# A change to a kernel

A Trainium2 kernel in raw Bass. Each change is traced through the code before it is run; then its result is given, and at the end why.

## The inputs

From the reference program:

~~~python
D_MODEL = 1024
BATCH = 1
SEQ = 256
DEPTH = 1
GRID_W = 64
CTX_LEN = 256
N_MIXERS = 2
A_HEADS = 4
A_DK = 128
A_DV = 256
N_DIR = 2
CHUNK = 64
D_FF = 2816
EPS = 1e-6
A_PROJ = 2 * A_HEADS * A_DK + A_HEADS * A_DV + D_MODEL + 2 * N_DIR * A_HEADS
N_A = sum(1 for i in range(DEPTH) if i % N_MIXERS == 0)
N_B = DEPTH - N_A
DEPTH_2 = 2
N_A_LAYERS = DEPTH_2 // 2
N_B_LAYERS = DEPTH_2 - N_A_LAYERS
N_SUBLAYERS = 3
GLA_HEADS = 4
GLA_DK = D_MODEL // 2 // GLA_HEADS
GLA_DV = D_MODEL // GLA_HEADS
GLA_GATE_RANK = 16
GLA_TAU = 16.0
GLA_CHUNK = 64
MLA_HEADS = 8
QK_NOPE = 128
QK_ROPE = 64
V_HEAD = 128
KV_LORA = 256
Q_LORA = 384
ROPE_THETA = 10000.0
Q_BLOCK = 128
MAX_POS_OFFSET = 1024
_drawn_inputs = setup_inputs
def setup_inputs(seed=0):
    out = dict(first_inputs(seed))
    for name, value in second_inputs(seed + 1).items():
        if name != "x":
            out[name + "_2"] = value
    return out
def setup_inputs(seed=0):
    import zlib
    import numpy as np
    out = dict(_drawn_inputs(seed))
    spreads = {}
    factors = {'g_ffn': 3.145,
     'a_head_gain': 5.197,
     'f_b_conv': 8.0,
     'kv_cond_b_2': 8.0,
     'mla_g_q_2': 3.983}
    for name, (base, spread) in spreads.items():
        noise = np.random.default_rng([zlib.crc32(name.encode()), seed]).standard_normal(out[name].shape)
        drawn = base * np.exp(spread * noise) if base else spread * noise
        out[name] = __import__('jax').numpy.asarray(drawn.astype(out[name].dtype))
    for name, factor in factors.items():
        out[name] = (out[name] * factor).astype(out[name].dtype)
    return out
~~~

## The kernel

This version passes the check below. Parts that the changes do not touch are left out, as marked.

~~~python
import concourse.bass as bass
from concourse import mybir
from contextlib import ExitStack
import numpy as np
D, SEQ, FF = 1024, 256, 2816
P = 128
DT = D // P
FT = FF // P
HEADS, DK, DV, CHUNK = 4, 128, 256, 64
MLA_HEADS, ROPE, Q_LORA = 8, 64, 384
EPS = 1e-6
TILES = 16
# ... lines 13 to 26 left out
FIRST_MODS = 16
# ... lines 28 to 54 left out
def build(nc, w_stream, m_stream, w_gup, xT, ctxT, c_cols, c_row, c2_row, cols_d, const_d,
# ... lines 56 to 58 left out
    LN_EXP = "natural_log_exp_and_others"
    ctx = ExitStack()
    with ctx:
        def sb(name, shape, dt=f32):
            return ctx.enter_context(nc.sbuf_tensor(name, shape, dt))
        sems = {}
        def sem(name):
            if name not in sems:
                sems[name] = ctx.enter_context(nc.semaphore(name))
            return sems[name]
# ... lines 69 to 75 left out
        hhi, hlo = hh[:, :, 0], hh[:, :, 1]
        con = sb("con", [P, N_CONST])
        cb = sb("cb", [P, D])
        T = sb("T", [P, 4, SEQ])
# ... lines 80 to 83 left out
        rd = sb("rd", [P, 2, SEQ])
        lnt = sb("lnt", [P, SEQ])
        rstd = sb("rstd", [P, 2, SEQ])
        junk = rstd[:].rearrange("p a b -> p (a b)")
# ... lines 88 to 94 stand in the diff
        rr = sb("rr", [P, len(ROW_NORMS)])
        cols = sb("cols", [P, N_COLS])
        mod = sb("mod", [P, N_MOD])
        modc = sb("modc", [P, FIRST_MODS])
        ccol = sb("ccol", [P, DT, 2])
        scol = sb("scol", [P, DT, 2])
        coef = sb("coef", [P, 16, DT])
        eps = sb("eps", [P, 1])
        def at(name, kb, shape, dt=f32):
            return nc.alloc_sbuf_tensor_at(name, shape, dt, offset=base + int(kb * 1024))
# ... lines 105 to 110 left out
        gfin = at("gfin", 0, [P, D])
        GU = at("GU", 0, [P, 2, 2, SEQ])
        XN = at("XN", 4, [P, D])
# ... lines 114 to 126 stand in the diff
        LB = at("LB", 12, [P, HEADS, SEQ])
        EB = at("EB", 16, [P, HEADS, SEQ])
        EN = at("EN", 20, [P, HEADS, SEQ])
        GV = at("GV", 24, [P, 2, D])
        SR = at("SR", 32, [P, DT, SEQ])
        GKU = at("GKU", 40, [P, HEADS, SEQ])
# ... lines 133 to 161 left out
        banks = ctx.enter_context(nc.psum_tensor("bank", [P, 8, 512], f32))
        bank = [banks[:, b] for b in range(8)]
        block = ctx.enter_context(nc.Block())
        def col(name, j=0, n=None):
            a, w = COL[name]
            return cols[:, a + j:a + j + (n or 1)]
# ... lines 168 to 170 left out
        ident, ones = cst("ident"), cst("ones")
# ... lines 172 to 191 left out
        def act_split(act, c):
            if c >= N_CHUNKS:
                return
            act.wait_ge(s_raw[c % RAW_SLOTS], 16 * (c // RAW_SLOTS + 1))
            if c >= HI_SLOTS:
                act.wait_ge(s_pe, c - HI_SLOTS + 1)
            nc.scalar.activation(w_hi(c, 0, CW), raw[:, c % RAW_SLOTS], ACT.Copy).then_inc(s_hi, 1)
        def dve_split(dve, c):
# ... lines 200 to 203 left out
            nc.vector.tensor_tensor(w_lo(c, 0, CW), raw[:, c % RAW_SLOTS], w_hi(c, 0, CW).bitcast(f32),
                                    ALU.subtract).then_inc(s_lo, 1)
        def mm(out, lhsT, rhs, start):
            return nc.tensor.matmul(out, lhsT, rhs, start=start, stop=True, skip_group_check=True)
# ... lines 208 to 227 left out
        s_h = sem("input_tile_split")
        s_hhi = sem("input_tile_rounded")
        def pe_pair(pe, c, bk, hi=hhi, lo=hlo, last=True, wait=None, between=None):
            pe.wait_ge(s_lo, c + 1)
            for m in range(2):
                if m and between:
                    between()
                for k in range(DT):
                    if m == 0 and wait is not None:
                        pe.wait_ge(s_h, wait + k + 1)
                    ins = mm3(bank[bk][:, m * SEQ:(m + 1) * SEQ], c, m * DT + k, hi[:, k], lo[:, k], k == 0)
            if last:
                ins.then_inc(s_pe, 1)
        def pe_first_chunks(pe, u0, parts):
            for k in range(DT):
                pe.wait_ge(s_h, u0 + k + 1)
# ... lines 244 to 259 left out
            return bank[2 * t + h][:]
        def out_ready(stage, t, h):
            i = 2 * t + h
# ... lines 263 to 271 stand in the diff
        TAIL = [(i, n) for i in range(4) for n in range(2)]
        HEAD_TAIL = [(0, 0), (1, 0), (2, 0), (0, 1), (1, 1), (2, 1), (3, 0), (3, 1)]
        def pe_out_last(pe, c0, k0, hi, lo, order=TAIL, first=lambda: None, second=lambda: None, mid=None):
            for i, n in order:
# ... lines 276 to 280 left out
                for g in range(2):
                    if (i, n, g) == (3, 1, 1) and mid is not None:
                        mid()
                    k = k0 + 2 * n + g
                    ins = mm3w(out_bank(t, h), c0 + n, g * D + h * 512, tok(hi, k, t), tok(lo, k, t), False)
                if i == 3:
                    ins.then_inc(s_pe, 1)
# ... lines 288 to 295 stand in the diff
            if table:
                act.preload_act_table_set(LN_EXP)
            for j in range(NORMS[n]):
                if wait is not None:
                    act.wait_ge(*wait(j))
                if n and j == 0:
                    act.wait_ge(s_stat, n)
                nc.scalar.activation(sq(n)[:, j], src(j), ACT.Square).then_inc(s_sq, 1)
        def pe_stat(pe, n):
            before = sum(NORMS[:n])
            if n:
                pe.wait_ge(s_ln, n)
            for j in range(NORMS[n]):
                pe.wait_ge(s_sq, before + j + 1)
                ins = mm(bank[7][:, (n % 2) * SEQ:(n % 2 + 1) * SEQ], ones, sq(n)[:, j], j == 0)
            ins.then_inc(s_stat, 1)
        def act_rstd(act, n, dim):
            act.wait_ge(s_stat, n + 1)
            if n:
                act.wait_ge(s_rstd, n)
            nc.scalar.activation(lnt[:], bank[7][:, (n % 2) * SEQ:(n % 2 + 1) * SEQ], ACT.Ln, bias=eps[:, 0:1],
                                 scale=1.0 / dim).then_inc(s_ln, 1)
            act.wait_ge(s_ln, n + 1)
            nc.scalar.activation(rstd[:, n % 2], lnt[:], ACT.Exp, scale=-0.5).then_inc(s_rstd, 1)
        def rs(n):
            return rstd[:, n % 2]
        s_vstep = sem("vector_step")
        vsteps = [0]
        def link(dve, ins):
            vsteps[0] += 1
            ins.then_inc(s_vstep, 1)
            dve.wait_ge(s_vstep, vsteps[0])
        s_astep = sem("scalar_step")
        asteps = [0]
        def alink(act, ins):
            asteps[0] += 1
            ins.then_inc(s_astep, 1)
            act.wait_ge(s_astep, asteps[0])
# ... lines 334 to 338 left out
        def dve_modulate(dve, n, A, sh, stage, src, hi=hhi, lo=hlo):
            u0 = U[stage]
            dve.wait_ge(s_rstd, n + 1)
            for j in range(DT + 1):
                if j < DT:
                    if u0 or j >= 3:
                        dve.wait_ge(s_h, u0 + max(j - 2, 0))
                    nc.vector.scalar_tensor_tensor(out=T[:, j % 3], in0=src[:, j], scalar=A(j), in1=rs(n),
                                                   op0=ALU.mult, op1=ALU.mult).then_inc(s_t, 1)
                if j:
                    k = j - 1
                    dve.wait_ge(s_hhi, u0 + k + 1)
                    nc.vector.scalar_tensor_tensor(out=lo[:, k], in0=T[:, k % 3], scalar=sh(k),
                                                   in1=hi[:, k].bitcast(f32), op0=ALU.add,
                                                   op1=ALU.subtract).then_inc(s_h, 1)
        def act_modulate(act, sh, stage, hi=hhi):
            t0 = MODULATED[stage]
            for j in range(DT):
                act.wait_ge(s_t, t0 + j + 1)
                nc.scalar.activation(hi[:, j], T[:, j % 3], ACT.Identity, bias=sh(j)).then_inc(s_hhi, 1)
        U, _n = {}, 0
# ... lines 360 to 398 left out
        def pe_pre(pe, pre, t, halves=(0, 1)):
            for half in halves:
                pe.wait_ge(s_xn, 4 * PRES.index(pre) + 2 * t + half + 1)
                for j in range(4 * half, 4 * half + 4):
# ... lines 403 to 406 left out
                    nc.tensor.transpose(turned(t, j), XN[:, j * P:(j + 1) * P], ident).then_inc(s_tpn, 1)
        def pe_turn_out(pe, t):
            for j in range(DT):
                if j % 4 == 0:
                    pe.wait_ge(s_xu, XU["f4"] + 2 * t + j // 4 + 1)
                nc.tensor.transpose(bank[(6, 4)[t] + j // 4][:, (j % 4) * P:(j % 4 + 1) * P],
                                    X[:, t, j * P:(j + 1) * P], ident).then_inc(s_tpn, 1)
# ... lines 414 to 416 left out
        def dve_half(dve, n):
# ... lines 418 to 422 left out
            nc.vector.tensor_scalar(uu[:, n:n + 1], ss[:, n, 0:1], 1.0 / D, EPS, ALU.mult, ALU.add).then_inc(s_uu, 1)
        def act_row_rstd(act, n, src, wait, out=False, between=None):
# ... lines 425 to 440 left out
            nc.scalar.activation(rr[:, n:n + 1], rl[:, n:n + 1], ACT.Exp, scale=-0.5).then_inc(s_rr, 1)
        def act_boundary(act, stage):
            pre = NEXT[stage]
            act.preload_act_table_set(LN_EXP)
            for t in range(2):
# ... lines 446 to 461 left out
                else:
                    act.wait_ge(s_tpn, turned_from(None) + 8 * t + 8)
                    nc.scalar.activation(OUT[:, 4:8, t * P:(t + 1) * P], four(bank[(7, 5)[t]][:]),
                                         ACT.Copy).then_inc(s_fo, 1)
# ... lines 466 to 469 left out
        def act_scaled(act, name, t, tiles):
# ... lines 471 to 473 left out
            for j in tiles:
                act.wait_ge(s_tpn, p0 + bank_turned(t, j))
                ins = nc.scalar.activation(TX[:, j], turned(t, j), ACT.Identity, bias=mod[:, m0 + j:m0 + j + 1],
                                           scale=coef[:, q, j:j + 1])
# ... lines 478 to 603 left out
        def dve_mod_unit(dve, u):
# ... lines 605 to 608 left out
            nc.vector.scalar_tensor_tensor(out=unit_row(u), in0=unit_row(u), scalar=1.0,
                                           in1=(cb if u < COND_UNITS else cb2)[:],
                                           op0=ALU.mult, op1=ALU.mult, accum_out=mod[:, a:a + 1]).then_inc(s_mused, 1)
        def mods(dve, n):
            for _ in range(n):
                dve_mod_unit(dve, units[0])
                units[0] += 1
        def dve_mod_bias(dve, a, b):
            dve.wait_ge(s_mused, b - FIRST_MODS)
            link(dve, nc.vector.tensor_tensor(mod[:, a:b], mod[:, a:b], cols[:, a:b], ALU.add))
# ... lines 619 to 622 left out
        def dve_gate_coef(dve, stage):
            if stage in PLAIN:
                a = 16 if stage == "lstm" else 40
                dve.wait_ge(s_mused, a + 8 - FIRST_MODS)
                nc.vector.tensor_tensor(mod[:, a:a + 8], mod[:, a:a + 8], cols[:, a:a + 8], ALU.add).then_inc(s_cgo, 1)
# ... lines 628 to 631 left out
            nc.vector.scalar_tensor_tensor(out=coef[:, POST_COEF[stage]], in0=mod[:, a:a + DT], scalar=w,
                                           in1=ng(layer, sub, 1), op0=ALU.mult, op1=ALU.mult).then_inc(s_cgo, 1)
        def dve_pre_coef(dve, pre):
            _, at_, q = PRE[pre]
            if pre == "f0":
                g = col("g_ffn", 0, 8)
            elif pre == "kv":
                g = col("kv_g", 0, DT)
            else:
                layer, sub = {"f1": (0, 0), "gla": (0, 1), "f2": (0, 2), "f3": (1, 0), "mla": (1, 1), "f4": (1, 2)}[pre]
                g = ng(layer, sub, 0)
            dve_coef_pre(dve, q, at_, g)
# ... lines 644 to 657 left out
        def pe_ffn(pe, f):
            c0, name = C_FFN[f], f"f{f}"
            pe.wait_ge(s_lo, c0 + 2)
            for t in range(2):
                for k in range(DT):
                    pe.wait_ge(s_h, second_ready(name, k) if t else first_ready(name, k))
# ... lines 664 to 699 left out
            if f == 3:
                pe.wait_ge(s_h, U["kv"] + 4)
# ... lines 702 to 726 left out
        def act_ffn(act, f, rows=lambda t: None, after=()):
# ... lines 728 to 730 left out
            nc.scalar.activation(TW[:, 0], bank[4][:], ACT.Copy).then_inc(s_ub, 1)
# ... lines 732 to 736 left out
            nc.scalar.activation(TW[:, 1], bank[5][:], ACT.Copy).then_inc(s_ub, 1)
# ... lines 738 to 744 left out
            for t in range(FT):
# ... lines 746 to 748 left out
                else:
# ... lines 750 to 753 left out
                    nc.scalar.activation(GU[:, t % 2], banks[:, b:b + 2, SEQ:], ACT.Copy).then_inc(s_part, 1)
                    act_split(act, c0 + t + 3)
                    act.wait_ge(s_add, ADDS * f + t - 1)
                if f == 0:
                    w = conv_columns(t)
                    nc.scalar.activation(CG, gate, ACT.Identity, bias=w[3], scale=w[1]).then_inc(s_cstep, 1)
# ... lines 760 to 763 left out
                nc.scalar.activation(hid_hi[:, t], T[:, t % 3], ACT.Copy).then_inc(s_hidhi, 1)
                rows(t)
            for d in range(FT // 2 - 1):
# ... lines 767 to 769 left out
                if d == 3 and f == 0:
                    act.wait_ge(s_gft, 1)
                    for h in range(2):
                        nc.scalar.activation(gfin[:, h * 512:(h + 1) * 512], bank[6 + h][:], ACT.Copy)\
# ... lines 774 to 780 stand in the diff
            c0, after = C_FFN[f], dict(after)
            def rest(t):
                dve.wait_ge(s_hidhi, FT * f + t + 1)
                nc.vector.tensor_tensor(hid_lo[:, t], T[:, t % 3], hid_hi[:, t].bitcast(f32),
                                        ALU.subtract).then_inc(s_hid, 1)
            for t in range(FT):
# ... lines 787 to 799 left out
                if f == 0:
# ... lines 801 to 804 left out
                    nc.vector.scalar_tensor_tensor(out=CG[:, 64:256], in0=gate[:, 0:192], scalar=w[0], in1=CG[:, 64:256],
                                                   op0=ALU.mult, op1=ALU.add).then_inc(s_cstep, 1)
                    dve.wait_ge(s_cstep, 2 * t + 2)
                    nc.vector.scalar_tensor_tensor(out=CG[:, 0:192], in0=gate[:, 64:256], scalar=w[2], in1=CG[:, 0:192],
                                                   op0=ALU.mult, op1=ALU.add).then_inc(s_conv, 1)
# ... lines 810 to 812 left out
                if t == 0:
                    dve.wait_ge(s_h, U["kv"] + 4 if f == 3 else U[f"f{f}"] + 11)
# ... lines 815 to 818 left out
                nc.vector.tensor_tensor(T[:, t % 3], SG[:, t % 3], value, ALU.mult).then_inc(s_prod, 1)
# ... lines 820 to 834 left out
        s_cb = sem("c_rows_silu")
        s_eps = sem("eps_set")
        s_qk, s_vb = sem("qk_bank_read"), sem("v_bank_read")
# ... lines 838 to 853 stand in the diff
            for k in range(DT):
                pe.wait_ge(s_lo, k + 1)
                for g in range(4):
                    mm(bank[g][:], c4[:, k], w_hi(k, g * 512, (g + 1) * 512), k == 0)
                    ins = mm(bank[g][:], c4[:, k], w_lo(k, g * 512, (g + 1) * 512), False)
# ... lines 859 to 883 left out
            for n, hi, lo in ((1, hhi, hlo), (0, chi, clo)):
                for k in range(DT):
                    if n == 0:
                        pe.wait_ge(s_h, U["ctx"] + k + 1)
# ... lines 888 to 902 left out
            def rows(h):
                if h:
                    pe.wait_ge(s_e, EXPS * h - 1)
                for d in range(2):
                    q = (d * 4 + h) * P
                    ins = mm(bank[2][:, d * SEQ:(d + 1) * SEQ], cst("sel")[0:36, q:q + P], mt[:], True)
                ins.then_inc(s_bc, 1)
            def scores(h):
                if h:
                    pe.wait_ge(s_p, 2 * h)
                for st in range(4):
# ... lines 914 to 955 stand in the diff
            rows(0)
            for st in range(4):
                ins = nc.tensor.transpose(bank[1][:, st * 36:(st + 1) * 36], ut[:, st * P:(st + 1) * P],
                                          ident[0:36, 0:36])
            for t in range(2):
                ins = nc.tensor.transpose(bank[1][:, (4 + t) * 36:(5 + t) * 36], th[:, t * P:(t + 1) * P],
                                          ident[0:36, 0:36])
            ins.then_inc(s_uT, 1)
# ... lines 964 to 1001 stand in the diff
            act.wait_ge(s_in[0], 16)
            nc.scalar.activation(scol[:], ccol[:], ACT.Silu).then_inc(s_scol, 1)
            act.wait_ge(s_scol, 1)
            act.wait_ge(s_eps, 1)
            for n in range(2):
                nc.scalar.activation(c4[:, :, 2 * n:2 * n + 1], scol[:, :, n:n + 1], ACT.Copy).then_inc(s_c4h, 1)
# ... lines 1008 to 1021 left out
            for g in range(4):
                nc.scalar.activation(mrow[:, g * 512:(g + 1) * 512], bank[g][0:4], ACT.Copy).then_inc(s_mrow, 1)
# ... lines 1024 to 1027 left out
            act_rstd(act, N_CTX, D)
            act_modulate(act, lambda j: modc[:, j:j + 1], "ctx", chi)
            act.wait_ge(s_xt, 1)
            for t in range(2):
                nc.scalar.activation(xrow(t, 1), out_bank(t, 1), ACT.Copy).then_inc(s_xc, 1)
# ... lines 1033 to 1039 stand in the diff
                    act_split(act, c + j + 2)
                if j == 6:
                    values_read(0)
                if j == 4:
                    act.wait_ge(s_gr, 1)
                    alink(act, nc.scalar.activation(ga[:], gf[:], ACT.Abs))
                    alink(act, nc.scalar.activation(ga[:], ga[:], ACT.Exp, scale=-1.0))
                    nc.scalar.activation(ga[:], ga[:], ACT.Ln, bias=1.0).then_inc(s_ga, 1)
                if j == 6:
                    act.wait_ge(s_gr, 2)
                    nc.scalar.activation(gb[:], ga[:], ACT.Exp, scale=-1.0).then_inc(s_ga, 1)
            def decay(h, d):
# ... lines 1052 to 1110 stand in the diff
        def dve_lstm(dve):
            c = C_LSTM
            nc.vector.memset(eps[:], EPS)
            nc.vector.memset(c4[:].bitcast(f32), 0.0).then_inc(s_eps, 1)
# ... lines 1115 to 1137 left out
            for j in range(2):
                dve.wait_ge(s_pe, c + j + 1)
                nc.vector.tensor_copy(flat(Q[:, 2 * j:2 * j + 2]), bank[4 + j][:]).then_inc(s_qk, 1)
            dve_modulate(dve, N_CTX, cq(0), lambda j: modc[:, j:j + 1], "ctx", XC, chi, clo)
            nc.vector.memset(gf[:], 0.0)
            dve.wait_ge(s_xt, 1)
            for t in range(2):
# ... lines 1145 to 1150 stand in the diff
            nc.vector.tensor_copy(gi[0:4], g_all[0:4])
            nc.vector.tensor_copy(two(gi[32:36]), two(g_all[32:36])[:, :, ::-1])
            nc.vector.tensor_copy(gf[0:4], g_all[64:68])
            nc.vector.tensor_copy(two(gf[32:36]), two(g_all[96:100])[:, :, ::-1]).then_inc(s_gr, 1)
            mods(dve, 2)
            for j in range(2):
                dve_split(dve, c + 3 + j + 2)
                dve.wait_ge(s_pe, c + 3 + j + 1)
                for n in range(2):
                    a = 2 + 2 * j + n
# ... lines 1161 to 1167 stand in the diff
            link(dve, nc.vector.tensor_tensor_scan(g_all[0:36], ones[0:36, 0:1].to_broadcast([36, 512]), gf[:], 0.0,
                                                   ALU.mult, ALU.add))
            link(dve, nc.vector.tensor_tensor(gi[:], gi[:], g_all[0:36], ALU.subtract))
            link(dve, nc.vector.tensor_tensor_scan(gf[:], gi[:], gi[:], 0.0, ALU.max, ALU.max))
            nc.vector.tensor_tensor(ga[:], gf[:], g_all[0:36], ALU.add).then_inc(s_gr, 1)
# ... lines 1173 to 1176 left out
            mods(dve, 2)
            dve_split(dve, c + 7)
            mods(dve, 2)
            dve_split(dve, c + 8)
            dve.wait_ge(s_ga, 2)
            nc.vector.tensor_copy(th[0:4], gb[0:4, SEQ:])
# ... lines 1183 to 1192 stand in the diff
            dve.wait_ge(s_uT, 1)
            nc.vector.tensor_copy(flat(uc[:]), bank[1][:, 0:216]).then_inc(s_uc, 1)
            mods(dve, 2)
            dve_split(dve, c + 10)
            dve.wait_ge(s_uc, 1)
            madd = cst("madd").rearrange("p (d s t) -> p d s t", d=2, s=2)
# ... lines 1199 to 1207 stand in the diff
                                                       in1=madd[:, d, st], op0=ALU.add, op1=ALU.add)\
                            .then_inc(s_arg, 1)
            def weighted(h):
                dve.wait_ge(s_s, h + 1)
                for n, d in enumerate((1, 0)):
                    dve.wait_ge(s_e, EXPS * h + 3 * (n + 1))
                    for b in range(2):
# ... lines 1215 to 1247 stand in the diff
            mods(dve, 2)
            dve_gate_coef(dve, "lstm")
# ... lines 1250 to 1283 stand in the diff
        def act_swiglu(act, f):
            stage = f"f{f}"
            def rows(t):
                if f == 3 and t == 1:
                    act.dma_start(CG.bitcast(i32), pos_d.partition_broadcast(P)).then_inc(s_pos, 16)
            act_ffn(act, f, rows, {7: lambda: act_cos_sin(act)} if f == 3 else ())
            act_boundary(act, stage)
        def bias(dve, stage):
# ... lines 1292 to 1324 left out
        def pe_gla(pe):
            c = C_GLA
            pe.wait_ge(s_lo, c + 2)
            for t in range(2):
                for k in range(DT):
                    pe.wait_ge(s_h, second_ready("gla", k) if t else first_ready("gla", k))
# ... lines 1331 to 1373 left out
            def updates(h):
# ... lines 1375 to 1377 left out
                for n in range(3):
                    half = slice(64 * (n % 2), 64 * (n % 2) + 64)
                    ins = mm(upd(n), kut[h % 2][half, n // 2], GV[half, n // 2, h * DV:(h + 1) * DV], n < 2)
                ins.then_inc(s_upd, 1)
            def output(h):
                pe.wait_ge(s_attr, h + 1)
                pe.wait_ge(s_st, 3 * h + 3)
                if h >= 2:
                    pe.wait_ge(s_y, 2 * HEADS + 2 * h - 2)
# ... lines 1387 to 1395 left out
            def out_chunk(j):
                pe.wait_ge(s_lo, c + 14 + j)
                pe.wait_ge(s_h, U["gla_y"] + 2 * j + 2)
                if j < 2:
                    pe_out_chunk(pe, c + 13 + j, 2 * j, hhi, hlo, j == 0)
# ... lines 1401 to 1426 left out
            pe.wait_ge(s_y, 4 * HEADS - 2)
# ... lines 1428 to 1430 left out
        flat = lambda x: x.rearrange("p a b -> p (a b)")
        def act_gla(act):
# ... lines 1433 to 1437 left out
            nc.scalar.activation(GV[:, 0, 0:512], bank[4][:], ACT.Copy).then_inc(s_gvb, 1)
            act_split(act, c + 3)
            act.wait_ge(s_pe, c + 2)
            nc.scalar.activation(GV[:, 1, 0:512], bank[5][:], ACT.Copy).then_inc(s_gvb, 1)
# ... lines 1442 to 1444 left out
            for h in range(HEADS):
                nc.scalar.activation(LA[:, h], bank[4 + h // 2][:, (h % 2) * SEQ:(h % 2 + 1) * SEQ], ACT.Identity,
                                     bias=col("b_gla", h)).then_inc(s_zr, 1)
# ... lines 1448 to 1450 left out
            nc.scalar.activation(LB[:], LB[:], ACT.Ln, bias=1.0).then_inc(s_gln, 1)
# ... lines 1452 to 1498 left out
        def dve_gla(dve):
# ... lines 1500 to 1560 left out
            def finish_head(h):
                dve.wait_ge(s_rstd, N_GHEAD + h + 1)
                dve.wait_ge(s_r, 4)
                dve.wait_ge(s_h, U["gla_y"] + 2 * h)
                for v in range(2):
                    ins = nc.vector.scalar_tensor_tensor(out=T[:, v], in0=gla_bank(h)[:, v * SEQ:(v + 1) * SEQ],
                                                         scalar=col("g_out", v), in1=rs(N_GHEAD + h),
                                                         op0=ALU.mult, op1=ALU.mult)
                link(dve, ins)
                for v in range(2):
                    nc.vector.tensor_tensor(T[:, v], T[:, v], SR[:, 2 * h + v], ALU.mult).then_inc(s_y, 1)
                for v in range(2):
                    j = 2 * h + v
                    dve.wait_ge(s_hhi, U["gla_y"] + j + 1)
                    nc.vector.tensor_tensor(hlo[:, j], T[:, v], hhi[:, j].bitcast(f32), ALU.subtract)\
                        .then_inc(s_h, 1)
# ... lines 1577 to 1611 left out
        def act_latent(act, l0, n, hi=lhi):
# ... lines 1613 to 1615 left out
        def dve_latent(dve, l0, n, norm, g, srcs, hi=lhi, lo=llo):
# ... lines 1617 to 1713 left out
        def dve_kv(dve):
# ... lines 1715 to 1727 left out
            for h in range(4):
                rows = slice(32 * h, 32 * h + 32)
# ... lines 1730 to 1801 left out
        def act_mla(act):
# ... lines 1803 to 1812 left out
            def exponentials(h):
                act.wait_ge(s_mxx, h + 1)
                for qb in range(2):
                    s = SC[:, h % 2, qb * P:qb * P + P * (qb + 1)]
                    ins = nc.scalar.activation(s, s, ACT.Exp, bias=mx[:, h % 2, qb:qb + 1],
                                               accum_out=sm[:, h % 2, qb:qb + 1])
# ... lines 1819 to 1834 left out
        def dve_mla(dve):
# ... lines 1836 to 1854 left out
            def rest_head(h):
                dve.wait_ge(s_hhi, U["mla_y"] + h + 1)
                nc.vector.tensor_tensor(hlo[:, h], mla_out(h), hhi[:, h].bitcast(f32), ALU.subtract).then_inc(s_h, 1)
# ... lines 1858 to 1922 left out
        def _(sp):
            sp.dma_start(ccol[:], c_cols).then_inc(s_in[0], 16)
            unit = [0]
            def rows(n):
                for u in range(unit[0], min(n, N_UNITS)):
                    if unit_ahead(u) is not None:
                        sp.wait_ge(s_mused, unit_ahead(u) + 1)
                    sp.dma_start(unit_row(u), m_stream[u]).then_inc(s_mod[unit_slot(u)], 16)
                    unit[0] = u + 1
# ... lines 1932 to 1987 left out
        at, w = CON[name]
# ... lines 1989 to 1999 left out
    for st in range(2):
# ... lines 2001 to 2009 left out
def kernel(**inputs):
# ... lines 2011 to 2018 left out
    for n, row in enumerate((0, 32, 64, 96)):
# ... lines 2020 to 2048 left out
    rows = np.concatenate([w_mod[:, FIRST_MODS * P:].T, v["cond_w_2"][0].T, v["kv_cond_w_2"].T, v["cond_w_2"][1].T])
# ... lines 2050 to 2076 left out
~~~

## The check

Each version is built for the chip and then run in the instruction-level simulator with its race detector on. The run must end, and the outputs must be finite and agree with the reference within bounds. A version can fail by a data race, a semaphore race, a deadlock, NaN or inf, wrong values, a read of memory that it has not written, or a refusal by the build. The simulator fills memory that was never written with NaN and refuses most reads of bytes that still belong to an earlier tile. The race detector takes semaphore waits and drains, with what follows from them, as order. Queue order serves between TensorE's matmuls and transposes, except in the row-tile case below; on another engine it does not order a compute instruction's write after an earlier compute instruction's read, whatever the distance. It also counts as data races, when nothing orders them, two engines on one PSUM bank and 32-partition quadrant, reads included; two matmuls from different row tiles of one tiling mode into one bank and quadrant; and two Pool instructions in which different Q7 cores both read or both write the same 16 partitions, the cores being counted from each operand's start partition. A wait on an engine's compute instruction covers its earlier compute instructions. Most reads of SBUF or PSUM bytes last written under another tensor's name are refused, padding included.

## Change 1, to the kernel above

~~~diff
--- before.py
+++ after.py
@@ -88,7 +88,8 @@
         arena = sb("arena", [P, 68 * 256])
         base = nc.sbuf_base - 68 * 1024
         uc = sb("uc", [P, 6, 36])
-        den = sb("den", [P, HEADS, 2, 2])
+        den = sb("den", [P, 2 * HEADS, 2])
+        yr = sb("yr", [P, 2 * HEADS, 3])
         ss = sb("ss", [P, len(ROW_NORMS), 2])
         uu = sb("uu", [P, len(ROW_NORMS)])
         rl = sb("rl", [P, len(ROW_NORMS)])
@@ -114,13 +115,14 @@
         khi = at("khi", 52, [P, DT, SEQ], f32r)
         klo = at("klo", 60, [P, DT, SEQ], f32r)
         OUT = at("OUT", 52, [P, DT, SEQ])
+        YA, YB = at("YA", 0, [P, 2, DV]), at("YB", 2, [P, 2, DV])
         chi = at("chi", 8, [P, DT, SEQ], f32r)
         OS = at("OS", 8, [P, DT, SEQ])
         clo = at("clo", 16, [P, DT, SEQ], f32r)
         EF = [at("EF0", 54, [P, 2, 4, SEQ]), at("EF1", 16, [P, 2, 4, SEQ])]
         Q = at("Q", 24, [P, HEADS, SEQ])
         K = at("K", 28, [P, HEADS, 2 * SEQ])
-        V = at("V", 36, [P, 4, D])
+        V = at("V", 36, [P, 4, HEADS, DV + 1])
         GQ = at("GQ", 0, [P, HEADS, SEQ])
         GK = at("GK", 4, [P, HEADS, SEQ])
         LA = at("LA", 8, [P, HEADS, SEQ])
@@ -263,9 +265,11 @@
             return (s_pe, OUT_LAST[stage] + 1) if i == 3 else (s_yb, 3 * STAGES.index(stage) + i + 1)
         def tok(buf, k, t):
             return buf[:, k, t * P:(t + 1) * P]
-        def pe_out_chunk(pe, c, k0, hi, lo, first):
+        def pe_out_chunk(pe, c, k0, hi, lo, first, fourth=None):
             for g in range(2):
                 for t, h in GROUPS:
+                    if fourth is not None and (t, h, g) == (1, 1, 0):
+                        pe.wait_ge(*fourth)
                     ins = mm3w(out_bank(t, h), c, g * D + h * 512, tok(hi, k0 + g, t), tok(lo, k0 + g, t),
                                first and g == 0)
             ins.then_inc(s_pe, 1)
@@ -288,8 +292,8 @@
                 elif n:
                     ins.then_inc(s_yb, 1)
         s_sq, s_stat, s_rstd, s_ln = sem("squares"), sem("mean_square"), sem("rstd"), sem("log_mean_square")
-        NORMS = [8, 8] + [2] * 4 + [2] * 4 + [2] + [3]
-        N_X1, N_CTX, N_LSTM, N_GHEAD, N_KVL, N_QL = 0, 1, 2, 6, 10, 11
+        NORMS = [8, 8] + [2] * 4 + [2] + [3]
+        N_X1, N_CTX, N_GHEAD, N_KVL, N_QL = 0, 1, 2, 6, 7
         def sq(n):
             return SQF if n < N_KVL else SQL
         def act_squares(act, n, src, wait=None, table=True):
@@ -774,7 +778,7 @@
                             .then_inc(s_gfin, 1)
                 if d in after:
                     after[d]()
-        UP_UNITS = [[3, 2, 2, 1, 1] + [1, 0, 1, 1, 0] * 3 + [1, 0], [2, 1] + [1] * 20, [2, 1] + [1] * 20,
+        UP_UNITS = [[2, 1, 1, 0, 1] + [1, 0, 1, 1, 0] * 3 + [1, 0], [2, 1] + [1] * 20, [2, 1] + [1] * 20,
                     [2, 1] + [1] * 20, [0] + [1] * 8 + [0] * 13]
         DOWN_UNITS = [[2, 1, 2, 1, 2, 1, 2, 2, 2, 0, 0]] + [[2, 1, 2, 1, 2, 1, 2, 1, 1, 0, 0]] * 3 + [[0] * 11]
         def dve_ffn(dve, f, after_up=lambda t: None, after=()):
@@ -838,16 +842,18 @@
         s_gr = sem("gates_read")
         s_ga, s_gd = sem("gate_exp_ln"), sem("gate_rows")
         s_uT, s_uc = sem("u_columns"), sem("u_columns_read")
-        s_os, s_ad, s_sg = sem("o_bank_read"), sem("denominators_abs"), sem("o_sigmoid")
-        s_rc, s_rb = sem("denominators_inverted"), sem("inverse_rows_turned")
+        s_os, s_sg = sem("o_bank_read"), sem("o_sigmoid")
         s_s = sem("qk_scores")
         s_arg, s_e = sem("decay_exponents"), sem("decay_weights")
-        s_p, s_den = sem("weighted_scores"), sem("denominators")
-        s_gw2, s_num = sem("normalised_scores"), sem("numerators")
+        s_p, s_num, s_rc = sem("weighted_scores"), sem("head_rows"), sem("denominators_inverted")
+        s_y0, s_y1, s_yr = sem("first_direction_scaled"), sem("directions_added"), sem("head_rows_rstd")
+        s_yn, s_yt = sem("head_rows_normalised"), sem("head_rows_turned")
         s_y = sem("gated_tile")
         EXPS = 6
-        def head_bank(h):
-            return bank[(6, 4)[h % 2]]
+        def row_bank(t, d):
+            return bank[4 + 2 * t + d]
+        def turned_bank(h):
+            return bank[3 if h < HEADS - 1 else 4]
         def pe_lstm(pe):
             c = C_LSTM
             pe.wait_ge(s_c4, 1)
@@ -914,42 +920,34 @@
                     ins = mm(bank[st // 2][:, (st % 2) * SEQ:(st % 2 + 1) * SEQ], K[:, h, st * P:(st + 1) * P],
                              Q[:, h], True)
                 ins.then_inc(s_s, 1)
-            def denominators(h):
+            def head_rows(h, t):
+                if h:
+                    pe.wait_ge(s_y1, 2 * h + t - 1)
                 for n, d in enumerate((1, 0)):
                     pe.wait_ge(s_p, 2 * h + n + 1)
-                    if h and n == 0:
-                        pe.wait_ge(s_ad, h)
+                    keys_of = [st for st in range(4) if st < 2 or (st - 2 >= t if d else st - 2 <= t)]
+                    for st in keys_of:
+                        ins = mm(row_bank(t, d)[:, 0:DV + 1], EF[h % 2][:, d, st, t * P:(t + 1) * P], V[:, st, h],
+                                 st == 0)
+                ins.then_inc(s_num, 1)
+            def turn_head(h):
+                pe.wait_ge(s_yn, 2 * h + 2)
+                if h:
+                    pe.wait_ge(s_y, 2 * h)
+                for v in range(2):
                     for t in range(2):
-                        at = 4 * t + 2 * d
-                        for st in range(4):
-                            ins = mm(bank[3][:, at:at + 2], EF[h % 2][:, d, st, t * P:(t + 1) * P], ones[:, 0:2],
-                                     st == 0)
-                ins.then_inc(s_den, 1)
-            def inverse_rows(h):
-                pe.wait_ge(s_rc, h + 1)
-                if h >= 2:
-                    pe.wait_ge(s_y, 2 * h - 2)
-                for d in range(2):
-                    for t in range(2):
-                        ins = nc.tensor.transpose(head_bank(h)[:, d * SEQ + t * P:d * SEQ + (t + 1) * P],
-                                                  den[:, h, t, d:d + 1].to_broadcast([P, P]), ident)
-                ins.then_inc(s_rb, 1)
-            def numerators(h):
-                pe.wait_ge(s_gw2, h + 1)
-                for v in range(2):
-                    for st in range(4):
-                        ins = mm(head_bank(h)[:, v * SEQ:(v + 1) * SEQ], V[:, st, h * DV + v * P:h * DV + (v + 1) * P],
-                                 EF[h % 2][:, 0, st], st == 0)
-                ins.then_inc(s_num, 1)
+                        ins = nc.tensor.transpose(turned_bank(h)[:, v * SEQ + t * P:v * SEQ + (t + 1) * P],
+                                                  YB[:, t, v * P:(v + 1) * P], ident)
+                ins.then_inc(s_yt, 1)
             def output_gate(j):
                 if j:
                     pe.wait_ge(s_os, j)
-                pe_pair(pe, c + 9 + j, 5)
+                pe_pair(pe, c + 9 + j, 3)
             def out_chunk(j):
                 pe.wait_ge(s_lo, c + 14 + j)
                 pe.wait_ge(s_h, U["lstm_y"] + 2 * j + 2)
                 if j < 2:
-                    pe_out_chunk(pe, c + 13 + j, 2 * j, hhi, hlo, j == 0)
+                    pe_out_chunk(pe, c + 13 + j, 2 * j, hhi, hlo, j == 0, None if j else (s_y, 2 * HEADS - 2))
             pe.wait_ge(s_in[5], 16)
             pe.wait_ge(s_gd, 1)
             pe.wait_ge(s_vb, 4)
@@ -964,38 +962,34 @@
             values(3)
             pe.wait_ge(s_uc, 1)
             scores(0)
-            pe.wait_ge(s_vb, 8)
             output_gate(0)
             rows(1)
             output_gate(1)
-            denominators(0)
             scores(1)
-            inverse_rows(0)
+            pe.wait_ge(s_vb, 8)
+            head_rows(0, 0)
+            head_rows(0, 1)
+            output_gate(2)
             rows(2)
-            output_gate(2)
-            numerators(0)
-            denominators(1)
             scores(2)
-            pe_stat(pe, N_LSTM)
-            inverse_rows(1)
+            head_rows(1, 0)
+            head_rows(1, 1)
+            rows(3)
             output_gate(3)
-            numerators(1)
-            rows(3)
-            denominators(2)
             scores(3)
-            pe_stat(pe, N_LSTM + 1)
-            inverse_rows(2)
-            numerators(2)
-            denominators(3)
-            pe_stat(pe, N_LSTM + 2)
-            inverse_rows(3)
+            head_rows(2, 0)
+            head_rows(2, 1)
+            pe.wait_ge(s_os, 4)
+            turn_head(0)
+            head_rows(3, 0)
+            turn_head(1)
+            head_rows(3, 1)
+            turn_head(2)
             out_chunk(0)
-            numerators(3)
-            pe.wait_ge(s_os, 4)
-            pe.wait_ge(s_y, 2 * HEADS - 2)
+            turn_head(3)
+            out_chunk(1)
+            pe.wait_ge(s_y1, 2 * HEADS)
             pe_gate_row(pe, "lstm", (5, 6))
-            pe_stat(pe, N_LSTM + 3)
-            out_chunk(1)
             pe_out_last(pe, c + 15, 4, hhi, hlo, HEAD_TAIL, lambda: out_chunk(2), lambda: out_chunk(3))
         def act_lstm(act):
             c = C_LSTM
@@ -1033,7 +1027,8 @@
             def values_read(half):
                 act.wait_ge(s_pe, c + 7 + 2 * half)
                 for b in (1, 3):
-                    nc.scalar.activation(V[:, b, half * 512:(half + 1) * 512], bank[b + 4 * half][:], ACT.Copy)\
+                    nc.scalar.activation(V[:, b, 2 * half:2 * half + 2, 0:DV],
+                                         bank[b + 4 * half][:].rearrange("p (h v) -> p h v", h=2), ACT.Copy)\
                         .then_inc(s_vb, 1)
             for j in range(9):
                 if j > 1:
@@ -1052,59 +1047,77 @@
                 e = EF[h % 2]
                 act.wait_ge(s_arg, 4 * h + 4)
                 if h >= 2:
-                    act.wait_ge(*((s_gw2, h - 1) if d else (s_num, h - 1)))
+                    act.wait_ge(s_num, 2 * h - 2)
                 for st in range(2):
                     nc.scalar.activation(e[:, d, st], bank[2][:, d * SEQ:(d + 1) * SEQ], ACT.Exp,
                                          bias=uc[:, st, 32 * d + h:32 * d + h + 1]).then_inc(s_e, 1)
                 nc.scalar.activation(e[:, d, 2:4], e[:, d, 2:4], ACT.Exp).then_inc(s_e, 1)
             def gate_read(j):
-                act_split(act, c + 9 + j + 2)
                 act.wait_ge(s_pe, c + 9 + j + 1)
-                nc.scalar.activation(flat(OS[:, 2 * j:2 * j + 2]), bank[5][:], ACT.Copy).then_inc(s_os, 1)
-            def magnitudes(h):
-                act.wait_ge(s_den, h + 1)
-                nc.scalar.activation(flat(den[:, h]), bank[3][:, 0:8:2], ACT.Abs).then_inc(s_ad, 1)
+                nc.scalar.activation(flat(OS[:, 2 * j:2 * j + 2]), bank[3][:], ACT.Copy).then_inc(s_os, 1)
+            def first_direction(h, t):
+                u = 2 * h + t
+                act.wait_ge(s_rc, u + 1)
+                if h:
+                    act.wait_ge(s_yn, u - 1)
+                nc.scalar.activation(YA[:, t], row_bank(t, 0)[:, 0:DV], ACT.Identity,
+                                     scale=den[:, u, 0:1]).then_inc(s_y0, 1)
+            def rows_rstd(h, t):
+                u = 2 * h + t
+                act.wait_ge(s_y1, u + 1)
+                alink(act, nc.scalar.activation(junk[:, t * DV:(t + 1) * DV], YA[:, t], ACT.Square,
+                                                accum_out=yr[:, u, 0:1]))
+                alink(act, nc.scalar.activation(yr[:, u, 1:2], yr[:, u, 0:1], ACT.Ln, bias=eps[:, 0:1],
+                                                scale=1.0 / DV))
+                nc.scalar.activation(yr[:, u, 2:3], yr[:, u, 1:2], ACT.Exp, scale=-0.5).then_inc(s_yr, 1)
             def round_head(h):
                 for j in (2 * h, 2 * h + 1):
                     act.wait_ge(s_y, j + 1)
-                    nc.scalar.activation(hhi[:, j], T[:, j % 2], ACT.Copy).then_inc(s_hhi, 1)
+                    nc.scalar.activation(hhi[:, j], T[:, j % 4], ACT.Copy).then_inc(s_hhi, 1)
             act.wait_ge(s_uc, 1)
             decay(0, 1)
             decay(0, 0)
             values_read(1)
+            act_split(act, c + 11)
             gate_read(0)
             decay(1, 1)
             decay(1, 0)
+            act_split(act, c + 12)
             gate_read(1)
-            magnitudes(0)
+            first_direction(0, 0)
+            first_direction(0, 1)
+            rows_rstd(0, 0)
+            rows_rstd(0, 1)
+            act_split(act, c + 13)
             gate_read(2)
-            def squares(h, table=False):
-                act_squares(act, N_LSTM + h, lambda j: head_bank(h)[:, j * SEQ:(j + 1) * SEQ],
-                            lambda j: (s_num, h + 1), table)
-            squares(0)
-            magnitudes(1)
             decay(2, 1)
             decay(2, 0)
-            act_rstd(act, N_LSTM, DV)
+            act_split(act, c + 14)
+            first_direction(1, 0)
+            first_direction(1, 1)
+            rows_rstd(1, 0)
+            rows_rstd(1, 1)
+            act_split(act, c + 15)
+            decay(3, 1)
+            decay(3, 0)
             gate_read(3)
             act.wait_ge(s_os, 4)
             nc.scalar.activation(OS[:], OS[:], ACT.Sigmoid).then_inc(s_sg, 1)
-            squares(1, True)
-            magnitudes(2)
-            decay(3, 1)
-            decay(3, 0)
-            act_rstd(act, N_LSTM + 1, DV)
+            act.preload_act_table_set(LN_EXP)
+            first_direction(2, 0)
+            first_direction(2, 1)
             round_head(0)
-            act_split(act, c + 15)
-            squares(2)
-            magnitudes(3)
-            act_rstd(act, N_LSTM + 2, DV)
+            rows_rstd(2, 0)
+            rows_rstd(2, 1)
+            first_direction(3, 0)
+            act_split(act, c + 16)
             round_head(1)
-            act_split(act, c + 16)
-            squares(3)
-            act_rstd(act, N_LSTM + 3, DV)
+            first_direction(3, 1)
             round_head(2)
+            rows_rstd(3, 0)
+            rows_rstd(3, 1)
             act_split(act, c + 17)
+            act.wait_ge(s_arg, 4 * HEADS)
             act_gate_row(act, "lstm", (5, 6))
             round_head(HEADS - 1)
             act_split(act, c + 18)
@@ -1145,6 +1158,7 @@
                 nc.vector.tensor_copy(xrow(t, 0), out_bank(t, 0)).then_inc(s_xc, 1)
             two = lambda x: x.rearrange("p (a b) -> p a b", a=2)
             dve.wait_ge(s_cb, 1)
+            mods(dve, 4)
             dve_split(dve, c + 4)
             dve.wait_ge(s_pe, c + 3)
             link(dve, nc.vector.tensor_scalar(g_all[:], bank[7][:], col("b_gate"), None, ALU.add))
@@ -1161,7 +1175,7 @@
                     nc.vector.tensor_scalar(K[:, 2 * j:2 * j + 2, (1 - n) * SEQ:(2 - n) * SEQ],
                                             bank[4 + a % 3][:].rearrange("p (m t) -> p m t", m=2),
                                             DK ** -0.5, None, ALU.mult).then_inc(s_qk, 1)
-                mods(dve, 3)
+                mods(dve, 2)
             dve.wait_ge(s_ga, 1)
             link(dve, nc.vector.scalar_tensor_tensor(out=gf[:], in0=gf[:], scalar=0.0, in1=ga[:], op0=ALU.min,
                                                      op1=ALU.subtract))
@@ -1183,10 +1197,12 @@
             nc.vector.tensor_copy(th[32:36], gb[32:36, SEQ:][:, ::-1]).then_inc(s_gd, 1)
             mods(dve, 2)
             def values_read(half):
+                if half == 0:
+                    nc.vector.memset(V[:, :, :, DV:], 1.0)
                 dve.wait_ge(s_pe, c + 7 + 2 * half)
                 for b in (0, 2):
-                    nc.vector.tensor_copy(V[:, b, half * 512:(half + 1) * 512], bank[b + 4 * half][:])\
-                        .then_inc(s_vb, 1)
+                    nc.vector.tensor_copy(V[:, b, 2 * half:2 * half + 2, 0:DV],
+                                          bank[b + 4 * half][:].rearrange("p (h v) -> p h v", h=2)).then_inc(s_vb, 1)
             values_read(0)
             mods(dve, 2)
             dve_split(dve, c + 9)
@@ -1199,9 +1215,9 @@
             def exponents(h):
                 e = EF[h % 2]
                 dve.wait_ge(s_bc, h + 1)
+                if h >= 2:
+                    dve.wait_ge(s_num, 2 * h - 2)
                 for d in (1, 0):
-                    if h >= 2:
-                        dve.wait_ge(*((s_gw2, h - 1) if d else (s_num, h - 1)))
                     for st in range(2):
                         nc.vector.scalar_tensor_tensor(out=e[:, d, 2 + st], in0=bank[2][:, d * SEQ:(d + 1) * SEQ],
                                                        scalar=uc[:, 2 + st, 32 * d + h:32 * d + h + 1],
@@ -1215,33 +1231,39 @@
                         e = flat(EF[h % 2][:, d, 2 * b:2 * b + 2])
                         ins = nc.vector.tensor_tensor(e, e, bank[b][:], ALU.mult)
                     ins.then_inc(s_p, 1)
-            def invert(h):
-                dve.wait_ge(s_ad, h + 1)
-                link(dve, nc.vector.tensor_tensor(den[:, h], den[:, h], uc[:, 4:6, h:36:32], ALU.max))
-                nc.vector.reciprocal(den[:, h], den[:, h]).then_inc(s_rc, 1)
-            def normalise(h):
-                e = EF[h % 2]
-                dve.wait_ge(s_rb, h + 1)
-                for d in range(2):
-                    row = head_bank(h)[:, d * SEQ:(d + 1) * SEQ].rearrange("p (a t) -> p a t", a=1)
-                    ins = nc.vector.tensor_tensor(e[:, d], e[:, d], row.to_broadcast([P, 4, SEQ]), ALU.mult)
-                link(dve, ins)
-                nc.vector.tensor_tensor(e[:, 0], e[:, 0], e[:, 1], ALU.add).then_inc(s_gw2, 1)
-            def finish_head(h):
-                dve.wait_ge(s_rstd, N_LSTM + h + 1)
+            def invert(h, t):
+                u = 2 * h + t
+                dve.wait_ge(s_num, u + 1)
+                n = banks[:, 4 + 2 * t:6 + 2 * t, DV]
+                link(dve, nc.vector.tensor_tensor(den[:, u], n, uc[:, 4 + t, h:36:32], ALU.max))
+                link(dve, nc.vector.scalar_tensor_tensor(out=den[:, u], in0=n, scalar=-1.0, in1=den[:, u],
+                                                         op0=ALU.mult, op1=ALU.max))
+                nc.vector.reciprocal(den[:, u], den[:, u]).then_inc(s_rc, 1)
+            def directions(h, t):
+                u = 2 * h + t
+                dve.wait_ge(s_y0, u + 1)
+                nc.vector.scalar_tensor_tensor(out=YA[:, t], in0=row_bank(t, 1)[:, 0:DV], scalar=den[:, u, 1:2],
+                                               in1=YA[:, t], op0=ALU.mult, op1=ALU.add).then_inc(s_y1, 1)
+            def normalise(h, t):
+                u = 2 * h + t
+                dve.wait_ge(s_yr, u + 1)
+                if h:
+                    dve.wait_ge(s_yt, h)
+                nc.vector.tensor_scalar(YB[:, t], YA[:, t], yr[:, u, 2:3], None, ALU.mult).then_inc(s_yn, 1)
+            def gated(h):
+                dve.wait_ge(s_yt, h + 1)
                 dve.wait_ge(s_sg, 1)
-                dve.wait_ge(s_h, U["lstm_y"] + 2 * h)
+                if h >= 2:
+                    dve.wait_ge(s_h, U["lstm_y"] + 2 * h - 2)
                 for v in range(2):
-                    ins = nc.vector.scalar_tensor_tensor(out=T[:, v], in0=head_bank(h)[:, v * SEQ:(v + 1) * SEQ],
-                                                         scalar=col("gain", 2 * h + v), in1=rs(N_LSTM + h),
-                                                         op0=ALU.mult, op1=ALU.mult)
-                link(dve, ins)
-                for v in range(2):
-                    nc.vector.tensor_tensor(T[:, v], T[:, v], OS[:, 2 * h + v], ALU.mult).then_inc(s_y, 1)
+                    nc.vector.scalar_tensor_tensor(out=T[:, 2 * (h % 2) + v], in0=turned_bank(h)[:, v * SEQ:(v + 1) * SEQ],
+                                                   scalar=col("gain", 2 * h + v), in1=OS[:, 2 * h + v],
+                                                   op0=ALU.mult, op1=ALU.mult).then_inc(s_y, 1)
+            def rest_head(h):
                 for v in range(2):
                     j = 2 * h + v
                     dve.wait_ge(s_hhi, U["lstm_y"] + j + 1)
-                    nc.vector.tensor_tensor(hlo[:, j], T[:, v], hhi[:, j].bitcast(f32), ALU.subtract)\
+                    nc.vector.tensor_tensor(hlo[:, j], T[:, j % 4], hhi[:, j].bitcast(f32), ALU.subtract)\
                         .then_inc(s_h, 1)
             dve.wait_ge(s_in[5], 16)
             exponents(0)
@@ -1250,34 +1272,58 @@
             values_read(1)
             dve_split(dve, c + 11)
             weighted(0)
-            mods(dve, 2)
+            mods(dve, 1)
             exponents(1)
+            mods(dve, 1)
+            weighted(1)
+            invert(0, 0)
+            directions(0, 0)
+            invert(0, 1)
+            directions(0, 1)
             dve_split(dve, c + 12)
-            mods(dve, 2)
-            invert(0)
-            weighted(1)
-            normalise(0)
+            normalise(0, 0)
+            normalise(0, 1)
+            exponents(2)
+            mods(dve, 1)
+            weighted(2)
+            invert(1, 0)
+            directions(1, 0)
+            invert(1, 1)
+            directions(1, 1)
+            exponents(3)
+            normalise(1, 0)
+            normalise(1, 1)
             dve_split(dve, c + 13)
-            exponents(2)
-            invert(1)
+            weighted(3)
+            invert(2, 0)
+            mods(dve, 1)
+            directions(2, 0)
+            invert(2, 1)
+            directions(2, 1)
+            gated(0)
+            invert(3, 0)
+            rest_head(0)
+            gated(1)
+            normalise(2, 0)
+            normalise(2, 1)
+            directions(3, 0)
+            invert(3, 1)
+            gated(2)
+            directions(3, 1)
+            rest_head(1)
             dve_split(dve, c + 14)
-            normalise(1)
-            weighted(2)
-            exponents(3)
-            finish_head(0)
-            invert(2)
-            normalise(2)
-            weighted(3)
+            normalise(3, 0)
+            normalise(3, 1)
+            rest_head(2)
+            mods(dve, 1)
             dve_split(dve, c + 15)
-            finish_head(1)
-            invert(3)
-            normalise(3)
-            finish_head(2)
+            mods(dve, 1)
+            gated(HEADS - 1)
+            dve_mod_bias(dve, 24, 40)
+            dve_pre_coef(dve, "f0")
+            rest_head(HEADS - 1)
             dve_split(dve, c + 16)
             dve_split(dve, c + 17)
-            dve_mod_bias(dve, 24, 40)
-            dve_pre_coef(dve, "f0")
-            finish_head(HEADS - 1)
             dve_split(dve, c + 18)
         def pe_swiglu(pe, f):
             pe_ffn(pe, f)
~~~

### Trace

1. Hunks in order.
 - `den` becomes [P,8,2] and `yr` [P,8,3] is new.
 - `YA`/`YB` are placed at 0 and 2 KiB, and V gains a 257th column per head.
 - `pe_out_chunk` gets `fourth`. NORMS loses the four LSTM entries, so N_GHEAD=2, N_KVL=6, N_QL=7.
 - UP_UNITS[0] loses 4.
 - New semaphores s_y0, s_y1, s_yr, s_yn, s_yt. `row_bank` is banks 4-7; `turned_bank` is bank 3, or 4 for the last head.
 - PE: `head_rows`, `turn_head`, the output gate in bank 3, a new order.
 - ACT: V copies by head, `first_direction`, `rows_rstd`, `T[:, j % 4]`, a new order.
 - DVE: early `mods(dve, 4)`, fewer mods in the K loop, memset of ones, `invert`, `directions`, `normalise`, `gated`, `rest_head`, a new order.

2. Space. V is 4·4·257·4 = 16448 bytes, from 36 KiB to 52 KiB + 64. K ends at 36 KiB and EF0 starts at 54 KiB, so neither is touched. `OUT` and `khi` share the last 64 bytes, but belong to other phases. Whether a gate buffer lies at 52 to 54 KiB, or a live one at 0 to 4, is in omitted lines and cannot be judged. The fixed allocations grow by under 1 KiB.

3. Is V written before it is read? `memset(V[:, :, :, DV:], 1.0)` precedes the DVE copies that increment s_vb; ACT fills b=1,3 and DVE b=0,2. `pe.wait_ge(s_vb, 8)` stands before `head_rows(0, 0)`, and a wait on a copy covers the earlier memset. The columns are disjoint from the ACT writes. Each bank's 512 columns split into heads 2·half and 2·half+1, matching the old order.

4. Matmul shapes. lhsT is EF [128 keys,128 queries], rhs is V [128,257], and the output is 257 fp32 = 1028 bytes, inside one bank. `st == 0` is always in `keys_of`, so every chain starts there. For t=0, d=0 the keys are 0,1,2; for t=0, d=1 they are 0,1,2,3; for t=1, d=0 all four; for t=1, d=1 0,1,3. These drop only whole blocks before or after the query tile, consistent with causal masks in the two directions; the mask table itself is omitted.

5. Algebra of `invert`. The first op gives max(n, uc), the second max(-n, that), hence max(|n|, uc), as Abs then max did. `uc[:, 4 + t, h:36:32]` has columns h and 32+h, two elements, matching `banks[:, 4+2t:6+2t, DV]`. Each instruction has one PSUM input, which is within the rule the Trainium skill's PSUM page gives for VectorE. Both read-after-writes are linked.

6. Row norm. Square with `accum_out`, then Ln with scale 1/DV and eps, then Exp(-0.5) are joined by `alink`. `junk` aliases rstd: could DVE still be reading rstd from the context modulate? `act.wait_ge(s_y1, u + 1)` covers all those earlier DVE reads. The shift of 4 in N_* keeps parity for rstd and for bank 7's halves, and s_stat, s_ln and s_rstd counts drop together.

7. YA and YB reuse. `first_direction` for u=2 waits s_yn 1, the reader of YA[:,0] for head 0; u=7 waits 6. `normalise(1,·)` waits s_yt 1, after `turn_head(0)` read YB. Both close.

8. PSUM banks.
 - `head_rows(1,0)` waits s_y1 1, which follows invert, first_direction and directions on banks 4 and 5; `head_rows(3,1)` waits 6.
 - Bank 3: gate j waits s_os j, `turn_head(0)` follows `pe.wait_ge(s_os, 4)`, and later turns wait s_y 2h. `out_chunk(0)` reaches bank 3 only after s_y 6, by `fourth`.
 - Banks 0 and 1 are free once s_p 8 was waited in head_rows(3). Weighted(3) waited s_e 24, so bank 2's readers are also done.
 - `turn_head(3)` in bank 4 waits s_yn 8, which follows y0 and y1 of head 3. `pe_gate_row` on 5,6 follows s_y1 8.
 - While ACT reads bank 4+2t, DVE's next PSUM read is bank 5+2t only after s_y0, or another bank.

9. T and hhi/hlo. T rows are 2·(h%2)+v = j%4 on both sides. `gated(2)` waits s_h U+2, the end of rest_head(0). gated(0) over modulate's reads: earlier linked DVE steps cover them. `round_head(0)` follows `gate_read(3)`, so all gate matmuls on hhi have finished.

10. EF reuse. exponents(2) and decay(2) wait s_num 2, both query tiles of head 0. exponents(3) and decay(3) wait 4. The counts match one s_num per (h,t).

11. Deadlock, early part. scores(1) needs s_p 2; then head_rows(0,·) and gate 2 need s_lo c+12 from `dve_split(dve, c + 11)`, issued before weighted(0). ACT reaches first_direction(0,0) after gate_read(1) and waits there for invert(0,0), which needs nothing that ACT issues after decay(1). All progress.

12. Middle. DVE stops at normalise(1,0) for s_yt 1. PE must pass gate 3 (split c+12 done), scores(3) (s_p 6), head_rows(2,·) (s_y1 3 and 4, done) and s_os 4. ACT must then pass `act_split(act, c + 15)` before decay(3) and gate_read(3). With HI_SLOTS of 2 this would need out_chunk(0) and hang. The old code, however, ran act_split(c+15) before magnitudes(3), which fed inverse_rows(3), itself ahead of out_chunk(0); a depth of 2 would have hung there. With 3 it needs s_pe c+13, gate 3. decay(3) has s_arg 16 because exponents(3) precedes normalise(1).

13. End. act_split(c+16) at depth 3 needs out_chunk(0): split c+13, s_h U+2 and s_y 6, all issued on DVE before `directions(3, 1)`. act_split(c+17) needs out_chunk(1): split c+14 and rest_head(1), both before normalise(3,0). gated(3) needs turn_head(3), fed by normalise(3,1). rest_head(3) comes before splits c+16 to c+18, and out_chunk(3) waits on the first of those. No cycle appears.

14. mods count. The LSTM gains 4, loses 1 twice, and goes from 4 to 6 in the last part: +4, against UP_UNITS −4. The printed calls now give 28 before `dve_mod_bias(dve, 24, 40)`, which needs 24. The early four follow `dve.wait_ge(s_cb, 1)`. Whether SP issues those rows early enough is in omitted lines.

15. Forecast. No printed line yields a fault. The riskiest new access is the transposed head landing in bank 3 between gate reads and out_chunk; `pe.wait_ge(*fourth)` and the s_y waits close it. Remaining doubt lies in the unseen arena map near 52 KiB and the SP order. The version is expected to pass.

Verdict before the run: it passes the check (chance of passing: 66 in 100).

### Result

The version passed the check. It also gave the right result on a Trainium2 chip.

## Why change 1 passed

A near version deadlocked:

~~~text
DeadlockException: Deadlock detected!
simulate(): machine quiescent with 51 timeline(s) still parked — deadlock:
  core 0 I-10928: parked on SemWait { wait: SyncWait { sync_type: semaphore, id: 112, ant_name: Some("input_tile_split"), wait_mode: sem_ge_imm, wait_value: Some(20), wait_reg: None }, receive_overhead_ns: 7 }
  core 0 I-1162: parked on SemWait { wait: SyncWait { sync_type: semaphore, id: 190, ant_name: Some("gated_tile"), wait_mode: sem_ge_imm, wait_value: Some(6), wait_reg: None }, receive_overhead_ns: 29 }
[cut]
~~~

From that version to this one:

~~~diff
--- before.py
+++ after.py
@@ -1074,5 +1074,5 @@
                 for j in (2 * h, 2 * h + 1):
                     act.wait_ge(s_y, j + 1)
-                    nc.scalar.activation(hhi[:, j], T[:, j % 2], ACT.Copy).then_inc(s_hhi, 1)
+                    nc.scalar.activation(hhi[:, j], T[:, j % 4], ACT.Copy).then_inc(s_hhi, 1)
             act.wait_ge(s_uc, 1)
             decay(0, 1)
@@ -1254,7 +1254,8 @@
                 dve.wait_ge(s_yt, h + 1)
                 dve.wait_ge(s_sg, 1)
-                dve.wait_ge(s_h, U["lstm_y"] + 2 * h)
+                if h >= 2:
+                    dve.wait_ge(s_h, U["lstm_y"] + 2 * h - 2)
                 for v in range(2):
-                    nc.vector.scalar_tensor_tensor(out=T[:, v], in0=turned_bank(h)[:, v * SEQ:(v + 1) * SEQ],
+                    nc.vector.scalar_tensor_tensor(out=T[:, 2 * (h % 2) + v], in0=turned_bank(h)[:, v * SEQ:(v + 1) * SEQ],
                                                    scalar=col("gain", 2 * h + v), in1=OS[:, 2 * h + v],
                                                    op0=ALU.mult, op1=ALU.mult).then_inc(s_y, 1)
@@ -1263,5 +1264,5 @@
                     j = 2 * h + v
                     dve.wait_ge(s_hhi, U["lstm_y"] + j + 1)
-                    nc.vector.tensor_tensor(hlo[:, j], T[:, v], hhi[:, j].bitcast(f32), ALU.subtract)\
+                    nc.vector.tensor_tensor(hlo[:, j], T[:, j % 4], hhi[:, j].bitcast(f32), ALU.subtract)\
                         .then_inc(s_h, 1)
             dve.wait_ge(s_in[5], 16)
~~~

The place most easily broken is the DVE order `gated(2)`, `directions(3, 1)`, `rest_head(1)`: head 2 is gated before head 1's remainder is taken.

In the near version `gated(h)` waited for s_h at `U["lstm_y"] + 2 * h`. For h=2 that is U+4, and only `rest_head(1)`, later on the same queue, raises s_h from U+2 to U+4. The queue waited for its own later instruction. I-10928, parked on "input_tile_split" at 20, is likely this wait; 20 fits U = 16, though U's value is left out. I-1162, on "gated_tile" at 6, is likely the PE wait `fourth` in `out_chunk(0)`: s_y reaches 6 only from `gated(2)`.

T already has four rows; this version uses all of them, by `2 * (h % 2) + v`, where the near version used two. `gated(2)` overwrites only head 0's rows, so its wait is U+2, met by `rest_head(0)`, which stands earlier. That remainder itself waited for s_hhi, so ACT's reads of the rows are over too. `gated(3)` waits U+4, after `rest_head(1)`. `T[:, j % 4]` on ACT and in `rest_head` reads the same rows.

The deciding rule comes from the code: an in-order queue cannot pass a wait that only its own later instruction meets.

The trace in hindsight. The forecast was right. Step 9 decided it: `gated(2)` waits U+2, the end of `rest_head(0)`, and rows agree as j%4. Steps 11 to 13 followed the queues and met no cycle.

One clause is false: step 11 has `head_rows(0,·)` need s_lo c+12, but only gate 2 waits on s_lo there, and `head_rows` waits on s_p and s_y1; its conclusion is unaffected. The recounts hold: 16448 bytes for V, s_e 11 and 24, s_y1 1 and 6, and 28 mods against 24 needed.

Step 12 infers a depth of at least 3 from the old order, HI_SLOTS being left out. Steps 2 and 14 left the arena near 52 KiB and the row order on SP open; the pass settles both for the simulator, and the chip gave the right result.

To carry over. When a reordering lets one head's write run before an earlier head's last read on the same queue, check that the buffer has rows for both and that the write's semaphore count is reached by instructions standing before it on that queue.
